# A change to a kernel

A Trainium2 kernel in raw Bass. Each change is traced through the code before it is run; then its result is given, and at the end why.

## The inputs

From the reference program:

~~~python
D_MODEL = 1024
BATCH = 1
SEQ = 1024
DEPTH = 1
CHUNK = 64
D_MIX = D_MODEL
M_HEADS = 4
M_WIDTH = D_MIX // 2
M_HEAD_DIM = M_WIDTH // M_HEADS
CONV_K = 4
A_HEADS = 4
A_WIDTH = D_MIX - M_WIDTH
A_VDIM = A_WIDTH // A_HEADS
A_QKDIM = A_VDIM // 2
D_IN = 4 * M_WIDTH + 2 * M_HEADS + 3 * A_WIDTH
N_BUCKETS = 32
MAX_DISTANCE = 128
Q_BLOCK = 128
N_EXPERTS = 32
TOP_K = 4
D_FF = D_MODEL
SWIGLU_LIMIT = 7.0
SWIGLU_ALPHA = 1.702
EXPERT_BLOCK = 128
EPS = 1e-5
kernel_name = "hybrid_mlstm_diffattn_moe_block"
_drawn_inputs = setup_inputs
def setup_inputs(seed: int = 0) -> dict:
    key = jax.random.key(seed)
    ks = jax.random.split(key, 24)
    f32 = jnp.float32
    nrm = lambda k, s, sc: jax.random.normal(k, s, f32) * sc
    gate_b = jnp.concatenate([
        nrm(ks[5], (DEPTH, M_HEADS), 0.1),
        3.0 + 3.0 * jax.random.uniform(ks[6], (DEPTH, M_HEADS), f32)], axis=-1)
    return {
        "x": jax.random.normal(ks[0], (BATCH, SEQ, D_MODEL), f32),
        "rel_bias": nrm(ks[1], (N_BUCKETS, A_HEADS), 0.5),
        "norm1_g": 1.0 + nrm(ks[2], (DEPTH, D_MODEL), 0.02),
        "w_in": nrm(ks[3], (DEPTH, D_MODEL, D_IN), D_MODEL ** -0.5),
        "conv_w": nrm(ks[4], (DEPTH, CONV_K, 2 * M_WIDTH), CONV_K ** -0.5),
        "conv_b": nrm(ks[7], (DEPTH, 2 * M_WIDTH), 0.01),
        "gate_b": gate_b,
        "mlstm_norm_g": 1.0 + nrm(ks[8], (DEPTH, M_WIDTH), 0.02),
        "lam_q1": nrm(ks[9], (DEPTH, A_QKDIM), 0.1),
        "lam_k1": nrm(ks[10], (DEPTH, A_QKDIM), 0.1),
        "lam_q2": nrm(ks[11], (DEPTH, A_QKDIM), 0.1),
        "lam_k2": nrm(ks[12], (DEPTH, A_QKDIM), 0.1),
        "diff_norm_g": 1.0 + nrm(ks[13], (DEPTH, A_VDIM), 0.02),
        "w_out": nrm(ks[14], (DEPTH, D_MIX, D_MODEL), D_MIX ** -0.5),
        "norm2_g": 1.0 + nrm(ks[15], (DEPTH, D_MODEL), 0.02),
        "router_w": nrm(ks[16], (DEPTH, D_MODEL, N_EXPERTS), D_MODEL ** -0.5),
        "router_b": nrm(ks[17], (DEPTH, N_EXPERTS), 0.01),
        "w_gu": nrm(ks[18], (DEPTH, N_EXPERTS, D_MODEL, 2 * D_FF), D_MODEL ** -0.5),
        "b_gu": nrm(ks[19], (DEPTH, N_EXPERTS, 2 * D_FF), 0.01),
        "w_down": nrm(ks[20], (DEPTH, N_EXPERTS, D_FF, D_MODEL), D_FF ** -0.5),
        "b_down": nrm(ks[21], (DEPTH, N_EXPERTS, D_MODEL), 0.01),
        "final_g": 1.0 + nrm(ks[22], (D_MODEL,), 0.02),
    }
def setup_inputs(seed=0):
    import zlib
    import numpy as np
    out = dict(_drawn_inputs(seed))
    spreads = {}
    factors = {'conv_b': 3.311, 'lam_k1': 4.294, 'b_gu': 8.0, 'b_down': 8.0, 'final_g': 2.824}
    for name, (base, spread) in spreads.items():
        noise = np.random.default_rng([zlib.crc32(name.encode()), seed]).standard_normal(out[name].shape)
        drawn = base * np.exp(spread * noise) if base else spread * noise
        out[name] = __import__('jax').numpy.asarray(drawn.astype(out[name].dtype))
    for name, factor in factors.items():
        out[name] = (out[name] * factor).astype(out[name].dtype)
    return out
~~~

## The kernel

This version passes the check below. Parts that the changes do not touch are left out, as marked.

~~~python
from contextlib import ExitStack
import numpy as np
import concourse.bass as bass
from concourse import mybir
F32 = mybir.dt.float32
F32R = mybir.dt.float32r
I32 = mybir.dt.int32
U32 = mybir.dt.uint32
ACT = mybir.ActivationFunctionType
ALU = mybir.AluOpType
X = mybir.AxisListType.X
P = 128
SEQ = 1024
D_MODEL = 1024
NT = SEQ // P
KT = D_MODEL // P
HEADS = 4
HD = 128
QKD = 64
CONV_K = 4
N_BUCKETS = 32
MAX_DISTANCE = 128
CHUNK = 64
N_REL = 3 * P - 1
# ... lines 25 to 28 left out
N_EXPERTS = 32
TOP_K = 4
D_FF = 1024
# ... lines 32 to 35 left out
    def __init__(self, sem, per=1, credit=0):
        self.sem, self.per, self.credit = sem, per, credit
    def at(self, turn, k):
        return turn * self.per + (self.credit + k)
class Chain:
    def __init__(self, per=0):
        self.per, self.base, self.n = per, 0, 0
    def turn(self, i):
        self.base, self.n = i * self.per, 0
# ... lines 45 to 84 left out
    arrays, at = {}, {}
    for table, c in tables.items():
        at[table], n = {}, 0
# ... lines 88 to 112 left out
def norm_and_turn(nc, k):
    S = k.steps
# ... lines 115 to 119 left out
    rows_stored = k.sem("bias_rows_stored")
# ... lines 121 to 132 left out
    x_turned = S("x_turned", NT)
# ... lines 134 to 136 left out
    with ExitStack() as c:
# ... lines 138 to 140 left out
        table = sb("table", [N_BUCKETS, HEADS])
        tabs = sb("tabs", [N_BUCKETS, HEADS, P])
        rows = sb("rows", [P, HEADS, N_REL])
# ... lines 144 to 181 left out
        def _(act):
# ... lines 183 to 188 left out
            def root(g):
# ... lines 190 to 192 left out
                nc.scalar.activation(ms[:, at], ssq[:, at], ACT.Sqrt, scale=1.0 / D_MODEL,
                                     bias=k.eps[:, 0:1]).then_inc(mean_eps.sem, 1)
# ... lines 195 to 302 left out
def token_projections(nc, k):
    S = k.steps
    GROUPS = 3
    HALF = HEADS * HD // 2
# ... lines 307 to 324 left out
    with ExitStack() as c:
        sb = lambda n, s, d=F32: c.enter_context(nc.sbuf_tensor(n, s, d))
        raw = [sb(f"wt_raw{p}", [P, KT, HALF]) for p in range(2)]
        wh = [sb(f"wt_h{p}", [P, KT, HALF], F32R) for p in range(2)]
        wl = [sb(f"wt_l{p}", [P, KT, HALF], F32R) for p in range(2)]
# ... lines 330 to 341 left out
        acc = [c.enter_context(nc.psum_tensor(f"acc{n}", [P, HEADS, HD], F32)) for n in range(4)]
# ... lines 343 to 404 left out
        def _(act):
# ... lines 406 to 421 left out
            nc.scalar.activation(ff, gacc[0:HEADS, :], ACT.Identity,
                                 bias=k.gate_b[:, 0:1]).then_inc(g_act.sem, 1)
# ... lines 424 to 510 left out
    at, n = {}, 0
# ... lines 512 to 519 left out
def heads(nc, k):
    S = k.steps
# ... lines 522 to 557 left out
    with ExitStack() as c:
# ... lines 559 to 561 left out
        wh = [sb(f"wc_h{p}", [P, KT, P], F32R) for p in two]
        wl = [sb(f"wc_l{p}", [P, KT, P], F32R) for p in two]
# ... lines 564 to 628 left out
        def _(pe):
# ... lines 630 to 642 left out
            def scores(g):
# ... lines 644 to 648 left out
                for a in range(0, n, 512):
                    cols = slice(a, min(a + 512, n))
                    for m in two:
                        rows = slice(m * QKD, (m + 1) * QKD)
# ... lines 653 to 727 left out
        def _(act):
            def high(n):
                past(act, w_loaded, 16 * (n + 1))
                past(act, unit_made, 8 * (n // 4) + FREE_AT[n % 4])
                nc.scalar.activation(wh[buffer_of(n // 4, n % 4)][:, :, :], raw[:, :, :], ACT.Copy).then_inc(w_high.sem, 1)
            def out(u):
# ... lines 734 to 741 left out
                nc.scalar.activation(dst, unit_ps[:, :], ACT.Copy).then_inc(unit_out.sem, 1)
            def smooth(h):
                for j in two:
                    past(act, conv_ready, 2 * h + j + 1)
                    x = (qT, kT)[j][h % 2]
                    nc.scalar.activation(x[:, :], x[:, :], ACT.Silu,
                                         bias=k.conv_b[:, j * HEADS + h:j * HEADS + h + 1]).then_inc(silu.sem, 1)
# ... lines 749 to 752 left out
            def keys(g):
# ... lines 754 to 757 left out
                nc.scalar.activation(kw[:, :], k_ps, ACT.Copy, scale=k.wk_col[:, t, h:h + 1]).then_inc(kw_ready.sem, 1)
            def copy_quad(g, a, b):
# ... lines 760 to 762 left out
                nc.scalar.activation(pdT[:, a:b, :].rearrange("p n q -> p (n q)"),
                                     turn_ps[:, 0:(b - a) * P], ACT.Copy).then_inc(turned_out.sem, 1)
# ... lines 765 to 773 left out
            def out_num(g):
                h, t = divmod(g, NT)
                past(act, niu, g + 1)
                nc.scalar.activation(oall[h % 2][:, t, 0:HD + 1], n_ps, ACT.Copy).then_inc(n_out.sem, 1)
            def out_values(g):
# ... lines 779 to 784 left out
                nc.scalar.activation(aall[:, t, :], pv_ps, ACT.Copy, scale=r).then_inc(pv_out.sem, 1)
            def roots(h):
                past(act, ms_ready, h + 1)
                past(act, squared, (h + 1) * NT)
                nc.scalar.activation(hms[:, :, :], hss[:, :, :], ACT.Sqrt, scale=1.0 / HD,
                                     bias=k.eps[:, 0:1]).then_inc(root.sem, 1)
            def copy_mix(h, j, half):
                past(act, turned, turn_at["mix", h, j, half] + 1)
                past(act, mix_stored[half], 16 * (2 * h + 1 - j))
                nc.scalar.activation(mixT[:, half, :], turn_ps[:, :], ACT.Copy).then_inc(turned_out.sem, 1)
# ... lines 795 to 846 left out
        def _(dve):
            step = Chain()
            def low(n):
# ... lines 850 to 852 left out
                dve.tensor_tensor(wl[p][:, :, :], raw[:, :, :], wh[p][:, :, :], ALU.subtract).then_inc(w_low.sem, 1)
# ... lines 854 to 892 left out
            def states(g):
# ... lines 894 to 896 left out
                if t == 0:
                    dve.tensor_copy(cst[:, 0:HD + 1], u_ps).then_inc(state.sem, 1)
                    dve.sem_inc(o_ready.sem, 1)
# ... lines 900 to 999 left out
class Kit:
    def __init__(self, nc, ctx, d, const_at):
        self.nc, self.ctx, self.d, self.const_at = nc, ctx, d, const_at
        self.passed = self.sem("waits_passed")
    def sb(self, name, shape, dt=F32):
        return self.ctx.enter_context(self.nc.sbuf_tensor(name, shape, dt))
# ... lines 1006 to 1008 left out
    def sem(self, name):
        return self.ctx.enter_context(self.nc.semaphore(name))
# ... lines 1011 to 1030 left out
ITEMS = 64
HALF_ROWS = P // 2
SPARE = 2 * P
MOST = SEQ // P
CH = 12
RAW = 6
HIGHS = 6
LOWS = 4
GROUP_OF = (0, 0, 1, 1, 2, 2, 3, 3, 4, 5, 4, 5)
LAST_CHUNK = (1, 3, 5, 7, 10, 11)
HALF_OF = (0, 1, 0, 1, 0, 1, 0, 1, 0, 0, 1, 1)
POOL_CHUNKS = (11,)
def mix_and_route(nc, k):
    S = k.steps
    x_tiles = k.d["x"].rearrange("(t p) d -> t p d", p=P)
    w_loaded = [S(f"wo_loaded{n}", 16) for n in range(KT // 2)]
    small_loaded = S("route_tables_loaded", 16)
    tables_loaded = S("tables_loaded", 16)
    w_high = S("wo_high", 1)
# ... lines 1050 to 1056 stand in the diff
    m_low = S("mix_low", 2, credit=2)
    o_made = S("out_made", 2, credit=2)
    h_ready = S("h_ready", 2, credit=2)
# ... lines 1060 to 1083 left out
    with ExitStack() as c:
        sb = lambda n, s, d=F32: c.enter_context(nc.sbuf_tensor(n, s, d))
        ps = lambda n, s: c.enter_context(nc.psum_tensor(n, s, F32))
        raw = lambda n: k.raw[n // 2][:, :, :].rearrange("p a b -> p (a b)")[:, n % 2 * D_MODEL:(n % 2 + 1) * D_MODEL]
        b_raw = [k.raw[4 + n // 2][0:2 * N_EXPERTS, 2 * (n % 2):2 * (n % 2) + 2, :].rearrange("p a b -> p (a b)") for n in range(3)]
        b_hi = sb("b_hi", [2 * N_EXPERTS, 1024], F32R)
        wh = sb("wo_h", [P, KT, D_MODEL], F32R)
        wl = sb("wo_l", [P, KT, D_MODEL], F32R)
# ... lines 1092 to 1131 left out
        def first(i, p):
# ... lines 1133 to 1139 left out
        def _(sp):
            for p in range(2):
                sp.sem_inc(stored[p].sem, stored[p].credit)
# ... lines 1143 to 1158 left out
            for q in range(2):
                for n in range(3):
                    sp.dma_start(b_raw[n][q * N_EXPERTS:(q + 1) * N_EXPERTS, :],
                                 k.d["b_experts"].rearrange("e g n -> e (g n)")[:, n * 1024:(n + 1) * 1024]).then_inc(b_loaded.sem, 16)
            sp.wait_ge(blanks.sem, blanks.at(0, 2))
            sp.dma_start(k.slot_table[0:N_EXPERTS * SEQ].rearrange("(p n) o -> p (n o)", p=P), blank[:, :]).then_inc(blank_stored.sem, 16)
            sp.dma_start(k.slot_table[N_EXPERTS * SEQ:].rearrange("(p n) o -> p (n o)", p=16), blank[0:16, 0:8]).then_inc(blank_stored.sem, 16)
            for n in range(SPARE // P):
                for rows in (k.h_dram, k.u2_dram):
                    sp.dma_start(rows[SEQ + n * P:SEQ + (n + 1) * P, :], zrow[:, :]).then_inc(rows_stored.sem, 16)
            def pair(i):
                for p in two:
# ... lines 1171 to 1176 left out
                    sp.dma_start(k.u2_dram[at, :], ut[p][:, :]).then_inc(stored[p].sem, 16)
                    if not is_last(i):
                        sp.wait_ge(stored[p].sem, stored[p].at(i, 32))
                        load_x(i + 1, p)
            chunks_after = {1: (0, 1), 2: (2, 3), 3: (4, 5)}
            for i in range(LAST + 1):
# ... lines 1183 to 1194 stand in the diff
            act.sem_inc(u_copied.sem, u_copied.credit)
            def high(i, p):
                act.wait_ge(loaded[p].sem, loaded[p].at(i, 16))
                act.wait_ge(o_made.sem, o_made.at(i, p - 1))
                nc.scalar.activation(mh[p][:, :, :], mx[p][:, :, :], ACT.Copy).then_inc(m_high.sem, 1)
            def mean_square(i, p):
# ... lines 1201 to 1207 left out
                nc.scalar.activation(sm[p][:, 1:2], sm[p][:, 0:1], ACT.Sqrt, scale=1.0 / D_MODEL,
                                     bias=k.eps[:, 0:1]).then_inc(root.sem, 1)
            def pair(i):
                for p in two:
# ... lines 1212 to 1215 left out
                    nc.scalar.activation(uT[:, :, :], t_ps[:, :, :], ACT.Copy).then_inc(u_copied.sem, 1)
# ... lines 1217 to 1219 left out
                    nc.scalar.activation(e4[:, :], t8[:, 0:TOP_K], ACT.Exp, bias=nt[:, 0:1],
                                         accum_out=es[:, 0:1]).then_inc(e_ready.sem, 1)
            high(0, 0)
            for n in range(KT):
                act.wait_ge(w_loaded[n // 2].sem, w_loaded[n // 2].at(0, 16))
                nc.scalar.activation(wh[:, n, :], raw(n), ACT.Copy).then_inc(w_high.sem, 1)
# ... lines 1226 to 1229 left out
        def _(pe):
            pe.sem_inc(logits.sem, logits.credit)
            pe.sem_inc(o_made.sem, o_made.credit)
            pe.sem_inc(u_turned.sem, u_turned.credit)
            def products(p, half, n):
                at = slice(half * 512, half * 512 + 512)
                return exact_products(pe, o_ps[p][:, at], (mh[p][:, n, :], ml[p][:, n, :]),
                                      (wh[:, n, at], wl[:, n, at]), n == 0, n == KT - 1)
# ... lines 1238 to 1285 left out
        def _(dve):
            dve.sem_inc(top.sem, top.credit)
            dve.sem_inc(rstd_ready.sem, rstd_ready.credit)
            step = Chain(PER)
            dve.sem_inc(m_low.sem, m_low.credit)
            dve.sem_inc(h_ready.sem, h_ready.credit)
# ... lines 1292 to 1321 left out
            def pair(i):
                step.turn(i)
                for p in two:
# ... lines 1325 to 1333 left out
                    dve.sem_inc(k.passed, 1)
# ... lines 1335 to 1359 left out
                dve.sem_inc(chain, step.left())
            low(0, 0)
            for n in range(KT):
                dve.wait_ge(w_high.sem, w_high.at(n, 1))
                dve.tensor_tensor(wl[:, n, :], raw(n), wh[:, n, :], ALU.subtract).then_inc(w_low.sem, 1)
# ... lines 1365 to 1420 left out
            dve.wait_ge(item_mm, 3)
            dve.tensor_copy(k.items[:, :], l_ps[0:1, 0:3 * ITEMS + 1]).then_inc(items, 1)
            dve.wait_ge(items, made.next())
# ... lines 1424 to 1430 stand in the diff
                if n:
                    pool.wait_ge(b_parts.sem, b_parts.at(0, n))
                pool.tensor_copy(k.bias[hi, n * 1024:(n + 1) * 1024], b_raw[n][hi, :])
                pool.tensor_copy(b_hi[lo, :], b_raw[n][lo, :]).then_inc(b_high.sem, 1)
                pool.wait_ge(b_high.sem, b_high.at(0, n + 1))
                pool.tensor_tensor(k.bias[lo, n * 1024:(n + 1) * 1024], b_raw[n][lo, :], b_hi[lo, :],
# ... lines 1437 to 1439 left out
            with pool.Fori(0, NT // 2) as i:
                for p in two:
                    pool.wait_ge(slot_ready.sem, slot_ready.at(i, p + 1))
                    pool.sem_inc(k.passed, 1)
                    for n in range(TOP_K):
                        pool.indirect_dma_start(
                            out=k.slot_table, out_offset=bass.IndirectOffsetOnAxis(ap=si[p][:, n:n + 1].bitcast(U32), axis=0),
                            in_=pair_of[p][:, n, :], in_offset=None).then_inc(scattered[p].sem, 16)
                    pool.wait_ge(scattered[p].sem, scattered[p].at(i, 64))
                    pool.sem_inc(pairs_sent.sem, 1)
ITEM_STEPS = 19
def experts(nc, k):
    S = k.steps
    H = HALF_ROWS
# ... lines 1454 to 1456 left out
    l_split_pool = S("w_low_split_pool", len(POOL_CHUNKS), credit=2)
    parts_used = S("parts_used", CH, credit=1)
# ... lines 1459 to 1467 stand in the diff
    y_read = S("y_read", 2, credit=2)
    gate_ready = S("gate_clamped", 4)
# ... lines 1470 to 1478 left out
    with ExitStack() as c:
        sb = lambda n, s, d=F32: c.enter_context(nc.sbuf_tensor(n, s, d))
        ps = lambda n, s: c.enter_context(nc.psum_tensor(n, s, F32))
        bias, raw = k.bias, k.raw
        wh = [sb(f"wh{s}", [P, 4, 512], F32R) for s in range(HIGHS)]
        wl = [sb(f"wl{s}", [P, 4, 512], F32R) for s in range(LOWS)]
        table = sb("pairs", [P, 2, 2], I32)
        ahead = sb("pairs_next", [P, 2, 2], I32)
        mine = sb("pairs_mine", [P, 2, 2], I32)
        xg = [sb(f"xg{b}", [P, D_MODEL]) for b in range(2)]
        xh, xl = sb("xh", [P, KT, P], F32R), sb("xl", [P, KT, P], F32R)
        ah, al = sb("ah", [P, KT, P], F32R), sb("al", [P, KT, P], F32R)
        xb = sb("xb", [P, KT, P], F32R)
        ab = sb("ab", [P, KT, P], F32R)
        sel = sb("sel", [P, 2, P], F32R)
        tg = sb("tg", [P, 2, 256])
        uc = sb("uc", [P, 2, 256])
# ... lines 1496 to 1502 stand in the diff
        count = lambda eng: eng.value_load(k.items[0:1, 3 * ITEMS:3 * ITEMS + 1], min_val=1, max_val=ITEMS - 2)
        gate = lambda rows, b: mine[rows, b, 1:2].bitcast(F32)
        def low_done(i, ch):
            turns, own = divmod(ch, CH)
# ... lines 1507 to 1511 left out
        def _(sp):
            def chunk(i, e, ch):
                sp.wait_ge(*low_done(i, ch - RAW))
                sp.dma_start(raw[ch % RAW][:, :, :], k.d["w_experts"][ds(e, 1), ch % CH].rearrange("o p k n -> (o p) k n")
                             ).then_inc(raw_loaded[ch % RAW].sem, 16)
            items = count(sp)
            with sp.Fori(0, items) as i:
                e = sp.value_load(k.items[0:1, ds(i, 1)], min_val=0, max_val=N_EXPERTS - 1)
                for ch in range(RAW, CH):
                    chunk(i, e, ch)
                e = sp.value_load(k.items[0:1, ds(i + 1, 1)], min_val=0, max_val=N_EXPERTS - 1)
                for ch in range(CH, CH + RAW):
                    chunk(i, e, ch)
            for s in range(RAW):
                sp.wait_ge(raw_loaded[s].sem, raw_loaded[s].at(items, 16))
            sp.sem_inc(k.passed, 1)
        def fetch(pool, n):
            slot = pool.value_load(k.items[0:1, ds(n + ITEMS, 1)], min_val=0, max_val=N_EXPERTS * SEQ - P)
# ... lines 1530 to 1540 stand in the diff
            pool.tensor_copy(sel[:, 1, 0:H], k.c["pick"][:, ds(e, 1)].broadcast_to([P, H])).then_inc(sel_ready.sem, 1)
        def pool_low(pool, i, ch):
            pool.wait_ge(h_split.sem, h_split.at(i, ch + 1))
            pool.wait_ge(parts_used.sem, parts_used.at(i, ch - LOWS + 1))
            pool.tensor_tensor(wl[ch % LOWS][:, :, :], raw[ch % RAW][:, :, :], wh[ch % HIGHS][:, :, :],
                               ALU.subtract).then_inc(l_split_pool.sem, 1)
        @block.gpsimd
        def _(pool):
            pool.sem_inc(l_split_pool.sem, l_split_pool.credit)
            pool.dma_start(mine[:, 0, :], k.slot_table[0:P, :]).then_inc(y_stored.sem, 32)
            fetch(pool, 0)
# ... lines 1552 to 1558 stand in the diff
            pool.tensor_copy(ahead[:, :, :], table[:, :, :]).then_inc(pairs_kept.sem, 1)
            pool.wait_ge(pairs_kept.sem, pairs_kept.at(0, 1))
# ... lines 1561 to 1570 stand in the diff
                pool.sem_inc(k.passed, 1)
                pool.tensor_copy(mine[:, :, :], ahead[:, :, :]).then_inc(mine_ready.sem, 1)
                pool.wait_ge(mine_ready.sem, mine_ready.at(i, 1))
                pool.wait_ge(xg_loaded.sem, xg_loaded.at(i, 64))
                pool.sem_inc(k.passed, 1)
                pool.tensor_copy(ahead[:, :, :], table[:, :, :]).then_inc(pairs_kept.sem, 1)
                pool.wait_ge(pairs_kept.sem, pairs_kept.at(i, 2))
                pool.sem_inc(k.passed, 1)
# ... lines 1579 to 1581 left out
                pool.wait_ge(parts_used.sem, parts_used.at(i, 10))
                pick(pool, i + 1)
                both = pool.value_load(k.items[0:1, ds(i + 2 * ITEMS, 1)], min_val=0, max_val=1)
                pool.wait_ge(y_read.sem, y_read.at(i, 2))
                pool.sem_inc(k.passed, 1)
                def add(b, rows, n):
                    pool.indirect_dma_start(
                        out=k.h_dram, out_offset=bass.IndirectOffsetOnAxis(ap=mine[rows, b, 0:1].bitcast(U32), axis=0),
                        in_=y[rows, b, :], in_offset=None, compute_op=ALU.add).then_inc(y_stored.sem, n)
                with pool.If(both > 0):
                    add(0, slice(0, P), 16)
                    add(1, slice(0, H), 16)
                with pool.Else():
                    add(0, slice(0, P), 32)
            items = count(pool)
            pool.wait_ge(xg_loaded.sem, xg_loaded.at(items, 32))
            pool.wait_ge(idx_loaded.sem, idx_loaded.at(items, 96))
            pool.wait_ge(y_stored.sem, y_stored.at(items, 32))
            pool.sem_inc(k.passed, 1)
        def per_item(eng, body):
            with eng.Fori(0, count(eng)) as i:
                both = eng.value_load(k.items[0:1, ds(i + 2 * ITEMS, 1)], min_val=0, max_val=1)
                with eng.If(both > 0):
# ... lines 1605 to 1607 left out
        @block.tensor
        def _(pe):
            pe.sem_inc(parts_used.sem, parts_used.credit)
# ... lines 1611 to 1621 stand in the diff
                for b in range(blocks):
# ... lines 1623 to 1673 stand in the diff
            def high(i, ch):
                act.wait_ge(raw_loaded[ch % RAW].sem, raw_loaded[ch % RAW].at(i, 16 * (ch // RAW + 1)))
                if ch >= HIGHS - 1:
                    act.wait_ge(parts_used.sem, parts_used.at(i, ch - HIGHS + 1))
                nc.scalar.activation(wh[ch % HIGHS][:, :, :], raw[ch % RAW][:, :, :], ACT.Copy).then_inc(h_split.sem, 1)
            def copy_x(b):
# ... lines 1680 to 1688 stand in the diff
                    act.wait_ge(y_read.sem, y_read.at(i, 0))
                else:
                    act.wait_ge(gate_ready.sem, gate_ready.at(i, g))
                    act.wait_ge(up_ready.sem, up_ready.at(i, g))
                nc.scalar.activation(hh[:, :], acc[g % 2][1][H:, :], ACT.Copy).then_inc(folded.sem, 1)
            def silu(i, g, blocks):
                act.wait_ge(gate_ready.sem, gate_ready.at(i, g + 1))
                nc.scalar.activation(tg[:, 0:blocks, :], tg[:, 0:blocks, :], ACT.Silu,
                                     scale=ALPHA).then_inc(sig_ready.sem, 1)
            def high_act(i, g, blocks):
                act.wait_ge(act_turned.sem, act_turned.at(i, g + 1))
                if g == 0:
                    act.wait_ge(parts_used.sem, parts_used.at(i, 0))
                last = nc.scalar.activation(ah[:, 2 * g:2 * g + 2, :], a_ps[:, 0, :, :], ACT.Copy, scale=1.0 / ALPHA)
                if blocks == 2:
                    last = nc.scalar.activation(ab[:, 2 * g:2 * g + 2, H:], a_ps[:, 1, :, 0:H], ACT.Copy,
                                                scale=1.0 / ALPHA)
                last.then_inc(a_high.sem, 1)
            def out(i, half, blocks):
# ... lines 1708 to 1714 stand in the diff
                else:
                    if half == 0:
                        act.wait_ge(gate_ready.sem, gate_ready.at(i, 4))
                        act.wait_ge(up_ready.sem, up_ready.at(i, 4))
                    else:
                        act.wait_ge(y_read.sem, y_read.at(i, 1))
# ... lines 1721 to 1726 stand in the diff
                    if blocks == 2:
                        fold_high(i, g)
                    silu(i, g, blocks)
# ... lines 1730 to 1738 stand in the diff
                high(i, CH + 4)
                out(i, 1, blocks)
                if blocks == 1:
                    act.wait_ge(y_read.sem, y_read.at(i, 2))
                    act.sem_inc(folded.sem, folded.per)
            nc.scalar.preload_act_table(ACT.Silu)
# ... lines 1745 to 1753 stand in the diff
            dve.sem_inc(act_ready.sem, act_ready.credit)
            dve.sem_inc(a_low.sem, a_low.credit)
            dve.memset(xg[1][H:, :], 0.0).then_inc(pairs_kept.sem, 1)
            dve.memset(tg[H:, 1, :], 0.0)
            dve.memset(uc[H:, 1, :], 0.0)
            def low(i, ch):
                if ch % CH in POOL_CHUNKS:
                    return
                dve.wait_ge(h_split.sem, h_split.at(i, ch + 1))
                if ch >= LOWS - 1:
                    dve.wait_ge(parts_used.sem, parts_used.at(i, ch - LOWS + 1))
                dve.tensor_tensor(wl[ch % LOWS][:, :, :], raw[ch % RAW][:, :, :], wh[ch % HIGHS][:, :, :],
                                  ALU.subtract).then_inc(l_split.sem, 1)
            def rest_x(b):
# ... lines 1768 to 1779 stand in the diff
                up_1 = dve.tensor_scalar(uc[:, 0, :], first[:, 256:512], LIMIT, -LIMIT, ALU.min, ALU.max)
                if blocks == 1:
                    up_1.then_inc(gu_read.sem, 1)
                    dve.sem_inc(up_ready.sem, 1)
                else:
                    dve.wait_ge(folded.sem, folded.at(i, g + 1))
                    dve.tensor_tensor(hh[:, :], second[0:H, :], hh[:, :], ALU.add).then_inc(gu_read.sem, 1)
                    dve.wait_ge(gu_read.sem, gu_read.at(i, g + 1))
                    dve.tensor_scalar(tg[0:H, 1, :], hh[:, 0:256], LIMIT, None, ALU.min).then_inc(gate_ready.sem, 1)
                    dve.tensor_scalar(uc[0:H, 1, :], hh[:, 256:512], LIMIT, -LIMIT, ALU.min, ALU.max).then_inc(up_ready.sem, 1)
                    dve.wait_ge(up_ready.sem, up_ready.at(i, g + 1))
                dve.wait_ge(gu_read.sem, gu_read.at(i, g + 1))
                dve.wait_ge(sig_ready.sem, sig_ready.at(i, g + 1))
                dve.wait_ge(act_turned.sem, act_turned.at(i, g - 1))
                dve.scalar_tensor_tensor(out=av[g % 2][:, 0:blocks, :], in0=uc[:, 0:blocks, :], scalar=1.0,
                                         in1=tg[:, 0:blocks, :], op0=ALU.add, op1=ALU.mult).then_inc(act_ready.sem, 1)
            def low_act(i, g, blocks):
                dve.wait_ge(a_high.sem, a_high.at(i, g + 1))
                at = slice(2 * g, 2 * g + 2)
                last = dve.scalar_tensor_tensor(out=al[:, at, :], in0=a_ps[:, 0, :, :], scalar=1.0 / ALPHA,
                                                in1=ah[:, at, :], op0=ALU.mult, op1=ALU.subtract)
                if blocks == 2:
                    last = dve.scalar_tensor_tensor(out=ab[:, at, 0:H], in0=a_ps[:, 1, :, 0:H], scalar=1.0 / ALPHA,
                                                    in1=ab[:, at, H:], op0=ALU.mult, op1=ALU.subtract)
                last.then_inc(a_low.sem, 1)
            def out_second(i, half):
                dve.wait_ge(folded.sem, folded.at(i, 5 + half))
                dve.scalar_tensor_tensor(out=y[0:H, 1, half * 512:half * 512 + 512], in0=acc[half][1][0:H, :],
# ... lines 1808 to 1813 stand in the diff
                    swiglu(i, g, blocks)
# ... lines 1815 to 1823 stand in the diff
                    out_second(i, 0)
                low(i, CH + 2)
                if blocks == 2:
                    out_second(i, 1)
# ... lines 1828 to 1836 stand in the diff
    ROOTS = NT // 2
    h_loaded, squares, root, rstd_ready, normed = k.norm_steps
    stored = S("out_stored", 16)
    g_loaded = S("fg_loaded", 16)
    with ExitStack() as c:
# ... lines 1842 to 1860 left out
        def _(act):
            for g in range(ROOTS):
# ... lines 1863 to 1866 left out
                at = slice(2 * g, 2 * g + 2)
                nc.scalar.activation(rms[:, at], ssq[:, at], ACT.Sqrt, scale=1.0 / D_MODEL,
                                     bias=k.eps[:, 0:1]).then_inc(root.sem, 1)
# ... lines 1870 to 1880 left out
def back(nc, k, out):
    k.h_dram = nc.dram_tensor("h_dram", (SEQ + SPARE, D_MODEL), F32, kind="Internal").ap()
    k.u2_dram = nc.dram_tensor("u2_dram", (SEQ + SPARE, D_MODEL), F32, kind="Internal").ap()
    k.slot_table = nc.dram_tensor("slot_table", (N_EXPERTS * SEQ + HALF_ROWS, 2), I32, kind="Internal").ap()
    k.items = k.sb("items", [1, 3 * ITEMS + 1], I32)
    with ExitStack() as c:
        k.route_cons = c.enter_context(nc.sbuf_tensor("route_cons", [P, k.d["route_consts"].shape[1]], F32))
        k.name_consts("route_consts", k.route_cons)
        k.raw = [c.enter_context(nc.sbuf_tensor(f"raw{s}", [P, 4, 512], F32)) for s in range(RAW)]
        k.bias = c.enter_context(nc.sbuf_tensor("bias", [P, 6 * 512], F32R))
# ... lines 1891 to 1894 left out
def lay_out(inputs):
# ... lines 1896 to 1909 left out
    half = lambda w: w.reshape(N_EXPERTS, 2, KT // 2, P, -1).transpose(1, 0, 3, 2, 4)
# ... lines 1911 to 1917 left out
    biases = np.stack([np.concatenate([bg[:, g * 256:(g + 1) * 256], bg[:, D_FF + g * 256:D_FF + (g + 1) * 256]], axis=1)
# ... lines 1919 to 1950 left out
~~~

## The check

Each version is built for the chip and then run in the instruction-level simulator with its race detector on. The run must end, and the outputs must be finite and agree with the reference within bounds. A version can fail by a data race, a semaphore race, a deadlock, NaN or inf, wrong values, a read of memory that it has not written, or a refusal by the build. The simulator fills memory that was never written with NaN and refuses most reads of bytes that still belong to an earlier tile.

## Change 1, to the kernel above

~~~diff
--- before.py
+++ after.py
@@ -1050,7 +1050,7 @@
     w_low = S("wo_low", 1)
     blanks = S("blanks_made", 1)
     blank_stored = S("blanks_stored", 32)
-    rows_stored = S("unused_rows_zeroed", 16)
+    rows_stored = S("unused_rows_zeroed_biases_doubled", 16)
     loaded = [S(f"mix_loaded{p}", 16) for p in range(2)]
     x_loaded = [S(f"residual_loaded{p}", 16) for p in range(2)]
     m_high = S("mix_high", 2, credit=2)
@@ -1183,12 +1183,13 @@
                 pair(i)
                 for ch in chunks_after.get(i, ()):
                     sp.wait_ge(w_low.sem, w_low.at(0, KT))
-                    if ch >= 4:
+                    if ch == 4:
                         sp.wait_ge(b_parts.sem, b_parts.at(0, 3))
+                        sp.dma_start(k.bias[2 * N_EXPERTS:, :].bitcast(F32), k.bias[0:2 * N_EXPERTS, :].bitcast(F32)).then_inc(rows_stored.sem, 16)
                     sp.dma_start(k.raw[ch][:, :, :], k.d["w_experts"][0, ch]).then_inc(k.raw_loaded[ch].sem, 16)
             for p in two:
                 sp.wait_ge(stored[p].sem, stored[p].at(NT // 2, 0))
-            sp.wait_ge(rows_stored.sem, rows_stored.at(4, 0))
+            sp.wait_ge(rows_stored.sem, rows_stored.at(5, 0))
         @block.scalar
         def _(act):
             act.sem_inc(m_high.sem, m_high.credit)
@@ -1424,7 +1425,6 @@
         @block.gpsimd
         def _(pool):
             pool.sem_inc(pairs_sent.sem, pairs_sent.credit)
-            pool.memset(k.bias[2 * N_EXPERTS:, :].bitcast(F32), 0.0)
             pool.wait_ge(b_loaded.sem, b_loaded.at(0, 96))
             hi, lo = slice(0, N_EXPERTS), slice(N_EXPERTS, 2 * N_EXPERTS)
             for n in range(3):
@@ -1459,9 +1459,9 @@
     idx_loaded = S("idx_loaded", 48)
     xg_loaded = S("xg_loaded", 32)
     pairs_kept = S("next_pairs_kept", 1, credit=2)
-    x_turned = S("xg_turned", 2)
-    x_high = S("xg_high", 2)
-    x_low = S("xg_low", 2)
+    x_turned = S("xg_turned", 2, credit=1)
+    x_high = S("xg_high", 2, credit=1)
+    x_low = S("xg_low", 2, credit=1)
     sel_ready = S("expert_picked", 1)
     gu_read = S("gate_up_read", 4)
     folded = S("second_high_copied", 6)
@@ -1496,7 +1496,8 @@
         hh = sb("hh", [H, 512])
         av = [sb(f"av{s}", [P, 2, 256]) for s in range(2)]
         y = sb("y", [P, 2, D_MODEL])
-        acc = [[ps(f"acc{s}{b}", [P, 512]) for b in range(2)] for s in range(2)]
+        banks = [ps(f"acc{n}", [P, 512]) for n in range(4)]
+        acc = [banks[0:2], banks[2:4]]
         x_ps = ps("x_ps", [P, KT, P])
         a_ps = ps("a_ps", [P, 2, 2, P])
         block = c.enter_context(nc.Block())
@@ -1530,11 +1531,11 @@
             pool.dma_start(table[:, 0, :], k.slot_table[ds(slot, P), :]).then_inc(idx_loaded.sem, 16)
             for q in range(2):
                 pool.dma_start(table[q * H:(q + 1) * H, 1, :], k.slot_table[ds(slot + P, H), :]).then_inc(idx_loaded.sem, 16)
-        def gather(pool):
-            for b, rows in ((0, slice(0, P)), (1, slice(0, H))):
-                pool.indirect_dma_start(
-                    out=xg[b][rows, :], out_offset=None, in_=k.u2_dram,
-                    in_offset=bass.IndirectOffsetOnAxis(ap=table[rows, b, 0:1].bitcast(U32), axis=0)).then_inc(xg_loaded.sem, 16)
+        def gather(pool, b):
+            rows = slice(0, H if b else P)
+            pool.indirect_dma_start(
+                out=xg[b][rows, :], out_offset=None, in_=k.u2_dram,
+                in_offset=bass.IndirectOffsetOnAxis(ap=table[rows, b, 0:1].bitcast(U32), axis=0)).then_inc(xg_loaded.sem, 16)
         def pick(pool, n):
             e = pool.value_load(k.items[0:1, ds(n, 1)], min_val=0, max_val=N_EXPERTS - 1)
             pool.tensor_copy(sel[:, 0, :], k.c["pick"][:, ds(e, 1)].broadcast_to([P, P]))
@@ -1552,7 +1553,8 @@
             pool.memset(sel[:, 1, H:].bitcast(F32), 0.0).then_inc(pairs_kept.sem, 1)
             pool.wait_ge(idx_loaded.sem, idx_loaded.at(0, 48))
             pool.sem_inc(k.passed, 1)
-            gather(pool)
+            gather(pool, 0)
+            gather(pool, 1)
             pick(pool, 0)
             pool.wait_ge(pairs_kept.sem, pairs_kept.at(0, 0))
             pool.wait_ge(xg_loaded.sem, xg_loaded.at(0, 32))
@@ -1561,10 +1563,13 @@
             pool.sem_inc(k.passed, 1)
             fetch(pool, 1)
             with pool.Fori(0, count(pool)) as i:
-                pool.wait_ge(x_turned.sem, x_turned.at(i, 2))
+                pool.wait_ge(x_turned.sem, x_turned.at(i, 0))
                 pool.wait_ge(idx_loaded.sem, idx_loaded.at(i, 96))
                 pool.sem_inc(k.passed, 1)
-                gather(pool)
+                gather(pool, 0)
+                pool.wait_ge(x_turned.sem, x_turned.at(i, 1))
+                pool.sem_inc(k.passed, 1)
+                gather(pool, 1)
                 pool.wait_ge(y_stored.sem, y_stored.at(i, 32))
                 pool.sem_inc(rows_added.sem, 1)
                 pool.wait_ge(pairs_kept.sem, pairs_kept.at(i, 1))
@@ -1611,11 +1616,10 @@
             def turn(b):
                 for n in range(KT):
                     last = pe.transpose(x_ps[:, n, :], xg[b][:, n * P:(n + 1) * P], k.c["ident"])
-                last.then_inc(x_turned.sem, 1)
-            def turn_x(i, b):
+                return last
+            def turn_next(i):
                 pe.wait_ge(xg_loaded.sem, xg_loaded.at(i, 64))
-                pe.wait_ge(x_low.sem, x_low.at(i, 2 + b))
-                turn(b)
+                turn(0).then_inc(x_turned.sem, 1)
             def turn_act(i, g, blocks):
                 pe.wait_ge(act_ready.sem, act_ready.at(i, g + 1))
                 pe.wait_ge(a_low.sem, a_low.at(i, g))
@@ -1623,51 +1627,82 @@
                     for n in range(2):
                         last = pe.transpose(a_ps[:, b, n, :], av[g % 2][:, b, n * P:(n + 1) * P], k.c["ident"])
                 last.then_inc(act_turned.sem, 1)
-            def products(i, ch, blocks):
+            def biases(i, g, blocks):
+                cols = lambda g: slice(g * 512, (g + 1) * 512)
+                upper, lower = slice(0, 2 * N_EXPERTS), slice(2 * N_EXPERTS, 4 * N_EXPERTS)
+                if g < 2 and (blocks == 2 or g == 0):
+                    pe.wait_ge(y_read.sem, y_read.at(i, g - 1))
+                elif g == 2 and blocks == 1:
+                    pe.wait_ge(y_read.sem, y_read.at(i, 0))
+                elif blocks == 2 or g >= 4:
+                    pe.wait_ge(gu_read.sem, gu_read.at(i, g - 1))
+                if blocks == 2:
+                    pe.matmul(acc[g % 2][0][:, :], sel[upper, 0, :], bias[upper, cols(g)], start=True, stop=False)
+                    pe.matmul(acc[g % 2][1][:, :], sel[lower, 1, :], bias[lower, cols(g)], start=True, stop=False)
+                elif g >= 4:
+                    pe.matmul(banks[g - 2][:, :], sel[upper, 0, :], bias[upper, cols(g)], start=True, stop=False)
+                elif g % 2 == 0:
+                    pe.matmul(banks[g][:, :], sel[upper, 0, :], bias[upper, cols(g)], start=True, stop=False)
+                    pe.matmul(banks[g + 1][:, :], sel[lower, 0, :], bias[lower, cols(g + 1)], start=True, stop=False)
+            def first_block(i, ch, blocks):
                 g, half = GROUP_OF[ch], HALF_OF[ch]
-                if half == 0:
-                    if g < 2:
-                        pe.wait_ge(y_read.sem, y_read.at(i, g - 1))
-                    else:
-                        pe.wait_ge(gu_read.sem, gu_read.at(i, g - 1))
-                    for b in range(blocks):
-                        pe.matmul(acc[g % 2][b][:, :], sel[:, b, :], bias[:, g * 512:(g + 1) * 512], start=True, stop=False)
                 pe.wait_ge(*low_done(i, ch))
                 w_hi, w_lo = wh[ch % HIGHS], wl[ch % LOWS]
-                hi, lo, both = (xh, xl, xb) if g < 4 else (ah, al, ab)
+                hi, lo = (xh, xl) if g < 4 else (ah, al)
+                out = acc[g % 2][0] if blocks == 2 else banks[g] if g < 4 else banks[g - 2]
                 for kk in range(4):
                     n = half * 4 + kk
-                    end = half == 1 and kk == 3
-                    out = acc[g % 2][0][:, :]
-                    pe.matmul(out, lo[:, n, :], w_hi[:, kk, :], start=False, stop=False)
-                    pe.matmul(out, hi[:, n, :], w_lo[:, kk, :], start=False, stop=False)
-                    last = pe.matmul(out, hi[:, n, :], w_hi[:, kk, :], start=False, stop=end)
-                    if blocks == 2:
-                        pe.matmul(acc[g % 2][1][0:H, :], both[:, n, H:], w_lo[:, kk, :], start=False, stop=False)
-                        last = pe.matmul(acc[g % 2][1][:, :], both[:, n, :], w_hi[:, kk, :], start=False, stop=end)
+                    pe.matmul(out[:, :], lo[:, n, :], w_hi[:, kk, :], start=False, stop=False)
+                    pe.matmul(out[:, :], hi[:, n, :], w_lo[:, kk, :], start=False, stop=False)
+                    last = pe.matmul(out[:, :], hi[:, n, :], w_hi[:, kk, :], start=False, stop=half == 1 and kk == 3)
+                return last
+            def second_block(ch):
+                g, half = GROUP_OF[ch], HALF_OF[ch]
+                w_hi, w_lo = wh[ch % HIGHS], wl[ch % LOWS]
+                both = xb if g < 4 else ab
+                out = acc[g % 2][1]
+                for kk in range(4):
+                    n = half * 4 + kk
+                    pe.matmul(out[0:H, :], both[:, n, H:], w_lo[:, kk, :], start=False, stop=False)
+                    last = pe.matmul(out[:, :], both[:, n, :], w_hi[:, kk, :], start=False, stop=half == 1 and kk == 3)
+                return last
+            def products(i, ch, blocks):
+                if HALF_OF[ch] == 0:
+                    biases(i, GROUP_OF[ch], blocks)
+                last = first_block(i, ch, blocks)
+                if blocks == 2:
+                    last = second_block(ch)
                 last.then_inc(parts_used.sem, 1)
             def item(i, blocks):
-                pe.wait_ge(x_low.sem, x_low.at(i, 2))
+                pe.wait_ge(x_low.sem, x_low.at(i, 0))
+                if blocks == 2:
+                    turn(1).then_inc(x_turned.sem, 1)
+                else:
+                    pe.sem_inc(x_turned.sem, 1)
                 pe.wait_ge(sel_ready.sem, sel_ready.at(i, 1))
-                for ch in range(8):
+                if blocks == 2:
+                    biases(i, 0, blocks)
+                    for ch in range(2):
+                        first_block(i, ch, blocks)
+                    pe.wait_ge(x_low.sem, x_low.at(i, 1))
+                    for ch in range(2):
+                        second_block(ch).then_inc(parts_used.sem, 1)
+                for ch in range(2 if blocks == 2 else 0, 8):
                     products(i, ch, blocks)
                     if ch >= 3 and ch % 2 == 1:
                         turn_act(i, (ch - 3) // 2, blocks)
                 pe.wait_ge(a_low.sem, a_low.at(i, 2))
                 products(i, 8, blocks)
-                turn_x(i, 0)
+                turn_next(i)
                 products(i, 9, blocks)
                 turn_act(i, 3, blocks)
-                turn_x(i, 1)
                 pe.wait_ge(a_low.sem, a_low.at(i, 4))
                 products(i, 10, blocks)
                 products(i, 11, blocks)
             pe.sem_inc(act_turned.sem, act_turned.credit)
             pe.wait_ge(pairs_kept.sem, pairs_kept.at(0, 0))
-            for b in range(2):
-                pe.wait_ge(xg_loaded.sem, xg_loaded.at(0, 32))
-                pe.wait_ge(x_low.sem, x_low.at(0, b))
-                turn(b)
+            pe.wait_ge(xg_loaded.sem, xg_loaded.at(0, 32))
+            turn(0).then_inc(x_turned.sem, 1)
             per_item(pe, item)
         @block.scalar
         def _(act):
@@ -1680,9 +1715,12 @@
                 if b == 0:
                     return nc.scalar.activation(xh[:, :, :], x_ps[:, :, :], ACT.Copy)
                 return nc.scalar.activation(xb[:, :, H:], x_ps[:, :, 0:H], ACT.Copy)
-            def high_x(i, b):
-                act.wait_ge(x_turned.sem, x_turned.at(i, 2 + b + 1))
-                copy_x(b).then_inc(x_high.sem, 1)
+            def high_next(i):
+                act.wait_ge(x_turned.sem, x_turned.at(i, 2))
+                copy_x(0).then_inc(x_high.sem, 1)
+            def high_second(i):
+                act.wait_ge(x_turned.sem, x_turned.at(i, 1))
+                copy_x(1).then_inc(x_high.sem, 1)
             def fold_high(i, g):
                 act.wait_ge(parts_used.sem, parts_used.at(i, LAST_CHUNK[g] + 1))
                 if g == 0:
@@ -1708,7 +1746,8 @@
                 act.wait_ge(parts_used.sem, parts_used.at(i, LAST_CHUNK[4 + half] + 1))
                 act.wait_ge(rows_added.sem, rows_added.at(i, 1))
                 act.wait_ge(mine_ready.sem, mine_ready.at(i, 1))
-                first = nc.scalar.activation(y[:, 0, half * 512:half * 512 + 512], acc[half][0][:, :], ACT.Copy,
+                source = acc[half][0] if blocks == 2 else banks[2 + half]
+                first = nc.scalar.activation(y[:, 0, half * 512:half * 512 + 512], source[:, :], ACT.Copy,
                                              scale=gate(slice(0, P), 0))
                 if blocks == 1:
                     first.then_inc(y_read.sem, 1)
@@ -1721,6 +1760,10 @@
                     nc.scalar.activation(hh[:, :], acc[half][1][H:, :], ACT.Copy,
                                          scale=gate(slice(H, P), 1)).then_inc(folded.sem, 1)
             def item(i, blocks):
+                if blocks == 2:
+                    high_second(i)
+                else:
+                    act.sem_inc(x_high.sem, 1)
                 high(i, HIGHS - 1)
                 for g in range(4):
                     high(i, 2 * g + HIGHS)
@@ -1730,9 +1773,8 @@
                     high(i, 2 * g + HIGHS + 1)
                     if g < 3:
                         high_act(i, g, blocks)
-                high_x(i, 0)
+                high_next(i)
                 high_act(i, 3, blocks)
-                high_x(i, 1)
                 high(i, CH + 2)
                 high(i, CH + 3)
                 out(i, 0, blocks)
@@ -1745,9 +1787,8 @@
             act.sem_inc(y_read.sem, y_read.credit)
             for ch in range(HIGHS - 1):
                 high(0, ch)
-            for b in range(2):
-                act.wait_ge(x_turned.sem, x_turned.at(0, b + 1))
-                copy_x(b).then_inc(x_high.sem, 1)
+            act.wait_ge(x_turned.sem, x_turned.at(0, 0))
+            copy_x(0).then_inc(x_high.sem, 1)
             per_item(act, item)
         @block.vector
         def _(dve):
@@ -1768,12 +1809,15 @@
                 if b == 0:
                     return dve.tensor_tensor(xl[:, :, :], x_ps[:, :, :], xh[:, :, :], ALU.subtract)
                 return dve.tensor_tensor(xb[:, :, 0:H], x_ps[:, :, 0:H], xb[:, :, H:], ALU.subtract)
-            def low_x(i, b):
-                dve.wait_ge(x_high.sem, x_high.at(i, 2 + b + 1))
-                rest_x(b).then_inc(x_low.sem, 1)
+            def low_next(i):
+                dve.wait_ge(x_high.sem, x_high.at(i, 2))
+                rest_x(0).then_inc(x_low.sem, 1)
+            def low_second(i):
+                dve.wait_ge(x_high.sem, x_high.at(i, 1))
+                rest_x(1).then_inc(x_low.sem, 1)
             def swiglu(i, g, blocks):
                 dve.wait_ge(parts_used.sem, parts_used.at(i, LAST_CHUNK[g] + 1))
-                first, second = acc[g % 2]
+                first, second = acc[g % 2] if blocks == 2 else (banks[g], None)
                 gate_1 = dve.tensor_scalar(tg[:, 0, :], first[:, 0:256], LIMIT, None, ALU.min)
                 if blocks == 1:
                     gate_1.then_inc(gate_ready.sem, 1)
@@ -1808,6 +1852,10 @@
                                          scalar=gate(slice(0, H), 1), in1=hh[:, :],
                                          op0=ALU.mult, op1=ALU.add).then_inc(y_read.sem, 1)
             def item(i, blocks):
+                if blocks == 2:
+                    low_second(i)
+                else:
+                    dve.sem_inc(x_low.sem, 1)
                 low(i, 3)
                 for g in range(4):
                     low(i, 2 * g + 4)
@@ -1815,9 +1863,8 @@
                     low(i, 2 * g + 5)
                     if g < 3:
                         low_act(i, g, blocks)
-                low_x(i, 0)
+                low_next(i)
                 low_act(i, 3, blocks)
-                low_x(i, 1)
                 low(i, CH)
                 low(i, CH + 1)
                 if blocks == 2:
@@ -1828,9 +1875,8 @@
             dve.sem_inc(l_split.sem, l_split.credit)
             for ch in range(LOWS - 1):
                 low(0, ch)
-            for b in range(2):
-                dve.wait_ge(x_high.sem, x_high.at(0, b + 1))
-                rest_x(b).then_inc(x_low.sem, 1)
+            dve.wait_ge(x_high.sem, x_high.at(0, 0))
+            rest_x(0).then_inc(x_low.sem, 1)
             per_item(dve, item)
 def final_norm(nc, k, out):
     S = k.steps
~~~

### Trace

1. Hunks in order.
 - `rows_stored` is renamed.
 - SP adds one SBUF to SBUF DMA of `k.bias` rows 0..63 into rows 64..127 at ch 4, and the last wait becomes `at(5, 0)`.
 - The Pool memset of bias rows 64.. goes.
 - `x_turned`, `x_high` and `x_low` get credit 1.
 - The four accumulators become `banks`, with `acc` as slices.
 - `gather` is split per block, and Pool waits `x_turned.at(i, 0)`, then `at(i, 1)`.
 - PE gets `biases` (K=64 halves), `first_block`, `second_block` and `turn_next`; the second block is turned at the start of its own item.
 - ACT and DVE get the matching `high_second`/`low_second`, or a bare `sem_inc` for one block.
 - One-block items use banks 0..3 for groups 0..3 and banks 2, 3 for groups 4, 5.

2. Bias DMA. Rows 0..63 are written by Pool, and `b_parts.at(0, 3)` is waited before the DMA. Does ch 5 still wait? It follows ch 4 on the same SP stream, after that wait. Increments: n in 0..1 times two tensors gives 4, plus 1 gives 5, times 16 is 80, which equals `at(5, 0)`. Both sides are bitcast to F32, so no cast is asked of an HWDGE queue. The rows are disjoint from those read. The wait closes the block before PE reads them.

3. Content of the doubled rows. Upper rows hold high and low parts for 32 experts each; lower rows are a copy. `sel` comes from `k.c["pick"]` over all 128 partitions. The lower matmuls need ones at 64+e and 96+e. The table is made in left-out lines that the diff does not touch. If those rows were zero, odd groups would lose their bias. This cannot be settled here.

4. Operand legality. `sel[lower, 1, :]` and `bias[lower, ...]` both start at partition 64, K=64, M=128, N=512, one bank. The two K=64 row tiles go to different banks, as the PSUM page of the Trainium skill demands for different row tiles. The following K=128 matmuls into the same bank come from the full array. The named collision concerns row tiles of one tiling mode, so this sequence is not that case.

5. PSUM reuse, one block. g=0 starts banks 0 and 1 after `y_read.at(i, -1)` = 2i+1, the previous half 0.
 - If the previous item had two blocks, half 0 read `acc[0]` = banks 0, 1, and `out_second` increments after ACT's `folded`: free.
 - If it had one block, banks 0 and 1 were last read by swiglu 0 and 1, and PE passed `gu_read.at(i-1, 4)` at g=5: free.
 - g=2 starts banks 2, 3 after `y_read.at(i, 0)` = 2i+2: both halves read.
 - g=4 takes bank 2 after `gu_read.at(i, 3)` (swiglu 2) and g=5 takes bank 3 after `gu_read.at(i, 4)`.
 - g=1 and g=3 find their bank biased by `banks[g + 1]`. Each `start=True` clears only its own bank.

 ACT reads `banks[2 + half]`, which matches `banks[g - 2]`.

6. PSUM reuse, two blocks. g=0 waits 2i+1 and g=1 waits 2i+2; banks 2, 3 used by a previous one-block item are then read. g=2 to 5 wait `gu_read.at(i, g-1)`, whose increment follows the fold. The open groups of blocks 0 and 1 are in separate banks, so running two `first_block`s before `second_block` loses nothing.

7. Counts. The prologue gives `x_turned` 1, `x_high` 1, `x_low` 1, equal to the credit. Item 0 adds 1 early and 1 late: 3 = `at(1, 0)`. Item 5 starts at 11, passes 12, ends at 13. The last item's late transpose uses the extra gather; `xg_loaded.at(items, 32)` still balances.

8. `xg`. Gather 0 of item i+1 follows `x_turned.at(i, 0)`, attached to the last transpose of `xg[0]`. Gather 1 follows `at(i, 1)`. PE reads `xg[1]` at item start, having waited `xg_loaded.at(i-1, 64)`, the full count of both DMAs. Item 0 has `at(0, 32)`. Rows H.. of `xg[1]` are zeroed behind `pairs_kept.at(0, 0)`.

9. `x_ps` and operands. `turn(1)` follows `x_low.at(i, 0)`, after ACT's and DVE's reads. `turn_next` follows `x_low.at(i, 1)` for two blocks. `xb` is rewritten after `x_turned.at(i, 1)`, later in PE order than the previous item's chunk 7. `xh` is rewritten after `at(i, 2)`, after chunk 7 of this item.

10. Deadlock. PE `turn(1)` needs only `x_low.at(i, 0)`; ACT `high_second`, then DVE `low_second`, release `x_low.at(i, 1)`. Meanwhile `first_block` 0 and 1 need lows 0 and 1, made in the prologue or by `low(i, CH)` and `low(i, CH + 1)`. Late: PE `turn_next` needs both gathers, and Pool is released by `at(i, 1)` at item start. ACT's `high(i, 13)` needs `parts_used` 8, already met. `low_next` precedes `low_act(3)`, and chunk 9 needs neither. No cycle. `pick(i + 1)` waits `parts_used` 10, after the g=5 bias at chunk 9.

11. Bare increments for one block. Can `act.sem_inc(x_high.sem, 1)` overtake a pending `copy_x(0)` increment? In steady state, `low_act(3)` on DVE follows its wait on `x_high.at(i, 2)`, PE chunk 10 waits `a_low.at(i, 4)`, and ACT's `out` waits chunk 11: ordered. For `x_low`, `low(i, CH + 2)` waits `parts_used.at(i, 11)`, which follows `a_low.at(i, 4)`: ordered. PE's own increment follows `x_low.at(i, 0)`: ordered.

12. The first item is different. ACT issues `copy_x(0).then_inc(x_high.sem, 1)` and then, if item 0 has one block, the bare increment with no printed wait between. DVE waits `x_high.at(0, 0)` = 1. The PSUM page says a sequencer increment is no completion signal, so it could meet that wait early; `x_low` has the same shape towards PE. This needs item 0 to have one block, which is decided by run-time routing: 4096 picks over 32 experts average exactly 128 rows. With two blocks, each early increment follows a real chain and the exposure is absent. It also depends on whether `sem_inc` is handled apart from the engine's queue, which the printed lines do not show.

13. Weighing. Nothing fails on every schedule. The remaining exposures are the first-item increment of step 12, conditional on routing and on how `sem_inc` is issued, and the unseen `pick` rows of step 3. The riskiest new access is the early bias start into banks 2 and 3 of a one-block item, closed by `pe.wait_ge(y_read.sem, y_read.at(i, 0))`. The forecast is a narrow pass, with a semaphore race as the main alternative.

Verdict before the run: it passes the check (chance of passing: 57 in 100).

### Result

The version was refused by the build.

~~~text
ValueError: Tensor name 'acc0' already used (TensorDebugInfo(tensor_name='acc0', format='NHC', shape=VecI64([128, 4, 128])))
  line 1984, in build: back(nc, k, out)
  line 1939, in back: experts(nc, k)
  line 1499, in experts: banks = [ps(f"acc{n}", [P, 512]) for n in range(4)]
  line 1481, in <lambda>: ps = lambda n, s: c.enter_context(nc.psum_tensor(n, s, F32))
~~~

## Trying a fix

The message says that `acc0` is already taken by a tensor of shape [128, 4, 128]. The printed allocation that fits is `nc.psum_tensor(f"acc{n}", [P, HEADS, HD], F32)` in `token_projections`, with P=128, HEADS=4, HD=128 and names `acc0` to `acc3`. Change 1 replaced `ps(f"acc{s}{b}", [P, 512])`, which gave `acc00`, `acc01`, `acc10`, `acc11`, by `ps(f"acc{n}", [P, 512])`, whose four names all repeat those. The build stops at the first, n=0, so leaving an `ExitStack` evidently does not release a name. A repair has to give four unused names and keep the flat list `banks`. The old names did build, and `n // 2`, `n % 2` reproduce them in order. Among the change's printed lines no other tensor gets a new name.

~~~diff
--- before.py
+++ after.py
@@ -1497,5 +1497,5 @@
         av = [sb(f"av{s}", [P, 2, 256]) for s in range(2)]
         y = sb("y", [P, 2, D_MODEL])
-        banks = [ps(f"acc{n}", [P, 512]) for n in range(4)]
+        banks = [ps(f"acc{n // 2}{n % 2}", [P, 512]) for n in range(4)]
         acc = [banks[0:2], banks[2:4]]
         x_ps = ps("x_ps", [P, KT, P])
~~~

The four names equal those of the version that passed, so the collision is gone; shapes, count and order of the PSUM allocations stay the same. The patch itself brings no new risk. The run now reaches what the refusal hid: the bare `act.sem_inc(x_high.sem, 1)` and `dve.sem_inc(x_low.sem, 1)` right after the prologue if item 0 has one block, and the unprinted `pick` rows 64 and up. A pass is somewhat likelier than not. Chance of passing: 64 in 100.

The patched version failed with a semaphore race.

~~~text
SemaphoreRace: Activation (I-8082) increments semaphore 238:xg_high from 1 to 2 and is not ordered after DVE (I-8224)'s wait for it >= 1, which can be met by Activation (I-7902) (incremented it to 1) and also by this update: on hardware the wait may pass after either.
~~~

### A second try, on top of the first

The name clash is gone; the race it hid now shows, the one step 12 of the trace suspected for `xg_high`. The printed lines that fit are the prologue's `copy_x(0).then_inc(x_high.sem, 1)`, which takes the count to 1, DVE's `dve.wait_ge(x_high.sem, x_high.at(0, 0))`, and `act.sem_inc(x_high.sem, 1)` in a one-block item 0. The bare increment is issued without waiting for the copy, so it can meet DVE's wait before `xh` is written. It has to be ordered after the counted increment, so ACT must first wait for `x_high.at(i, 0)`, the count before it; no other engine is held. `dve.sem_inc(x_low.sem, 1)` has the same slip against PE's wait for `x_low.at(i, 0)`. PE's bare `x_turned` increment already follows that wait.

~~~diff
--- before.py
+++ after.py
@@ -1764,4 +1764,5 @@
                     high_second(i)
                 else:
+                    act.wait_ge(x_high.sem, x_high.at(i, 0))
                     act.sem_inc(x_high.sem, 1)
                 high(i, HIGHS - 1)
@@ -1856,4 +1857,5 @@
                     low_second(i)
                 else:
+                    dve.wait_ge(x_low.sem, x_low.at(i, 0))
                     dve.sem_inc(x_low.sem, 1)
                 low(i, 3)
~~~

Each wait asks for 2i+1, which the prologue and the i earlier items supply through work already issued on the same engine, so it cannot deadlock. The bare increment to 2i+2 then follows every counted increment and can no longer stand in for a copy. Totals stay unchanged. What remains is a further race or wrong values from the unprinted `pick` rows in the lower bias half, neither yet reached by a run. Chance of passing: 77 in 100.

The patched version passed the check.

The passing run confirms both repairs together. It did not test the `x_low` wait alone, and the patched version was not run on a chip. The patch cures the race: each bare increment now follows a completed counted one. It gives up only ACT's and DVE's running on past that unfinished work. "It has to be ordered after the counted increment, so ACT must first wait for `x_high.at(i, 0)`" is too strong: ACT's waiting for `x_low.at(i, 0)` would order the increment after DVE's wait, which is enough.

## Why change 1 failed

With plain `nc.psum_tensor` calls as here, a tensor name may be used once in a build, and a use in another phase counts, closed `ExitStack` or not; the refusal shows it. The two-digit names protected these lines.

For the race: an increment that a `>=` wait did not count and that can stand in for a counted one must be ordered after the wait or after the counted increments. Before the change, the printed `x_high` and `x_low` increments were each attached to the copy or subtraction they announce.

On a chip. The build refuses this version, so no program exists and nothing reaches a chip.

The trace in hindsight. No step checked the names of the new tensors. Step 1 recorded that the four accumulators become `banks`, and steps 4 to 6 traced their legality and reuse; the string `f"acc{n}"` was taken as free. The phases' separate prefixes, `wt_h`, `wc_h`, `wo_h` and `wh`, hinted that names are shared across the whole kernel.

Step 13's "Nothing fails on every schedule" is false: the build refuses this version every time, before any schedule exists. The semaphore race that it kept as the main alternative was real, but hidden behind the refusal.

Step 12 found that race, and the run after the first try reported it for `xg_high`. Its weighing was too mild: the check took the bare increment as able to meet the wait early, so the doubt about how `sem_inc` is issued was no ground for a pass. Step 12 also named the same shape for `x_low`; no message reported that one, and the patched version orders both.

The bank and semaphore counts in steps 5 to 7 hold on recounting. Step 11 rightly finds the bare increments of later items ordered, which leaves the first item as the place of the fault.

Step 3's "odd groups would lose their bias" is inexact. With zero rows there, a one-block item would lose it in groups 1 and 3 but not in group 5, and a two-block item would lose it for the second block in every group. The lower `pick` rows are still not printed; that they hold what is needed is inferred from the passing run's agreement with the reference.

To carry over. When a change adds or renames a tensor or alters the format string that builds its name, expand the string for every index. Compare the results with all other tensor names of the same build, including those of functions whose `ExitStack` has already closed. Where a bare increment stands in for work that is skipped, check the first turn separately: the waits that order it in later turns may not exist yet.
